# A change to a kernel

A Trainium2 kernel in raw Bass. Each change is traced through the code before it is run; then its result is given, and at the end why.

## The inputs

From the reference program:

~~~python
D_MODEL = 1024
BATCH = 1
SEQ = 512
DEPTH = 1
CHUNK = 64
CONV_CH = D_MODEL
CONV_WIDTH = 31
SG_WIDTH = D_MODEL
SG_HEADS = 8
SG_HEAD_DIM = SG_WIDTH // SG_HEADS
SG_BLOCK = 128
N_GROUPS = 4
EXPERTS_PER_GROUP = 8
N_EXPERTS = N_GROUPS * EXPERTS_PER_GROUP
TOP_K = 2
D_EXPERT = D_MODEL // 2
EXPERT_BLOCK = 256
IN_COLS = 2 * CONV_CH + 2 * SG_WIDTH + 2 * D_MODEL
EPS = 1e-6
N_HEADS_A = 8
HEAD_DIM_A = 64
N_IDX_HEADS = 16
IDX_DIM = 64
TOPK_MAX = 256
N_HEADS_B = 8
QK_NOPE_DIM = 64
QK_ROPE_DIM = 32
V_DIM_B = 64
Q_LORA = 384
KV_LORA = 256
D_MIX = N_HEADS_A * HEAD_DIM_A + N_HEADS_B * V_DIM_B
D_FF = 2816
ROPE_THETA = 10000.0
Q_BLOCK = 128
PROJ_SIZES = (
    N_HEADS_A * HEAD_DIM_A,
    HEAD_DIM_A,
    HEAD_DIM_A,
    N_IDX_HEADS * IDX_DIM,
    IDX_DIM,
    N_IDX_HEADS,
    Q_LORA,
    KV_LORA,
    QK_ROPE_DIM,
)
D_PROJ = sum(PROJ_SIZES)
_drawn_inputs = setup_inputs
def setup_inputs(seed=0):
    out = dict(first_inputs(seed))
    for name, value in second_inputs(seed + 1).items():
        if name != "x":
            out[name + "_2"] = value
    return out
def setup_inputs(seed=0):
    import zlib
    import numpy as np
    out = dict(_drawn_inputs(seed))
    spreads = {}
    factors = {'conv_ln_g': 2.897,
     'sg_ln_g': 3.708,
     'sg_ln_b': 3.307,
     'b_sg': 4.55,
     'b_router_group': 3.818,
     'b_router_expert': 4.312,
     'g_q_lat_2': 5.801,
     'g_kv_lat_2': 3.269,
     'g_ffn2_2': 3.158}
    for name, (base, spread) in spreads.items():
        noise = np.random.default_rng([zlib.crc32(name.encode()), seed]).standard_normal(out[name].shape)
        drawn = base * np.exp(spread * noise) if base else spread * noise
        out[name] = __import__('jax').numpy.asarray(drawn.astype(out[name].dtype))
    for name, factor in factors.items():
        out[name] = (out[name] * factor).astype(out[name].dtype)
    return out
~~~

## The kernel

This version passes the check below. Parts that the changes do not touch are left out, as marked.

~~~python
from contextlib import ExitStack
import numpy as np
import concourse.bass as bass
from concourse import mybir
P = 128
T = 512
TT = T // P
D = 1024
KT = D // P
EPS = 1e-6
CONV_W = 31
PAD = CONV_W - 1
# ... lines 13 to 16 left out
GROUPS, PER_GROUP = 4, 8
EXPERTS = GROUPS * PER_GROUP
D_EXP = 512
TOP = 2
CAP, CAP_BITS = 64, 6
PASSES = (TOP * T) // CAP + EXPERTS
# ... lines 23 to 25 left out
BIG = 1.0e5
# ... lines 27 to 31 left out
NOPE, ROPE, VB = 64, 32, 64
# ... lines 33 to 52 left out
N_UP = 11
# ... lines 54 to 63 left out
K_HALF = 1220
K_CA = 1224
K_SA, K_CBT, K_SB = K_CA + T, K_CA + 2 * T, K_CA + 3 * T
K_N = K_CA + 4 * T
# ... lines 68 to 70 left out
def constants():
# ... lines 72 to 76 left out
    def rotation(starts, half):
        m = np.zeros((P, P), np.float32)
        for s in starts:
            for j in range(half):
                m[s + half + j, s + j] = -1
                m[s + j, s + half + j] = 1
# ... lines 83 to 88 left out
    c[:, K_HALF] = p // CAP
    def angles(dim):
        inv = np.float32(10000.0) ** (-np.arange(0, dim, 2, dtype=np.float32) / np.float32(dim))
        return np.arange(T, dtype=np.float32)[None, :] * inv.astype(np.float32)[:, None]
# ... lines 93 to 102 left out
def program(nc, A, out):
    with ExitStack() as ctx:
# ... lines 105 to 108 left out
        NR = GROUPS + EXPERTS
        const = sb("const", K_N)
# ... lines 111 to 113 left out
        sched = sb("schedule", 2 * PASSES + 3 + EXPERTS, I32)
        e_int = sb("expert_of_pass", 2 * PASSES, I32)
        mix_gain = sb("mix_gain", 8)
        g_cur = [sb(f"gather_now{b}", 1, I32) for b in range(2)]
        s_cur = [sb(f"scatter_now{b}", 1, I32) for b in range(2)]
        pos_i = sb("slot_of_token", TT * TOP, I32)
        row_gain = sb("gathered_row_gain", 8)
        gather_row = sb("gather_row", PASSES + 4, I32)
# ... lines 122 to 124 left out
        raw_ = sb("w_raw", RAW * CK * CN)
# ... lines 126 to 140 left out
        ident, ones = const[:, K_ID:K_ID + P], const[:, K_ONE:K_ONE + P]
# ... lines 142 to 163 left out
        S_LAST = S_END + EXPERTS
        AR = 25600
        with ExitStack() as c1:
            hhi_ = c1.enter_context(nc.sbuf_tensor("h_hi", [P, KT * T], F32R))
            hlo_ = c1.enter_context(nc.sbuf_tensor("h_lo", [P, KT * T], F32R))
            with nc.sbuf_tensor("arena1", [P, AR + 112], F32) as ar1:
                pass
            row_weight, small = ar1[:, AR:AR + PASSES + 4], ar1[:, AR + PASSES + 4:AR + 112]
# ... lines 172 to 220 left out
        y_tok = hx_[:, :].rearrange("p (t j d) -> p t j d", t=TT, j=TOP)
        hot_of = [stat_mean[:, :], stat_std[:, :]]
        token_col = eps_t[:, 1:3]
        xgT = [raw_[:, b * 512:b * 512 + 512].rearrange("p (c m) -> p c m", m=P) for b in range(2)]
# ... lines 225 to 227 left out
        psum = ctx.enter_context(nc.psum_tensor("psum", [P, 8, T], F32))
# ... lines 229 to 235 left out
        w_raw = [sem(f"w_raw{i}") for i in range(RAW)]
# ... lines 237 to 277 left out
        dchain = sem("dve_step")
# ... lines 279 to 312 left out
        def hold_clock(eng, b, n, cols=256):
            for _ in range(n):
                eng.matmul(psum[:, b, 0:cols], ones, const[:, 0:cols], start=True, stop=True)
        def rows_ready(eng, stage, half, t):
            if t < TT - 1:
                eng.wait_ge(x1_r, (TT - 1) * (2 * stage + half) + t + 1)
            else:
                group_read(eng, ROWS_G[stage] + half)
        def turn_half(eng, bt, half, ready=None):
            for t in range(TT):
                if ready is not None:
                    ready(t)
                for k in range(4 * half, 4 * half + 4):
# ... lines 326 to 341 left out
        def square_half(eng, stage, half, ts):
            for t in ts:
                rows_ready(eng, stage, half, t)
                square_row(eng, junk[:, :], rows_tok[:, t, half * HALF:half * HALF + HALF],
                           stat(R_B if half else R_A, t))
# ... lines 347 to 354 left out
        def on_diagonal(eng, scales, n):
            eng.tensor_tensor(diag.rearrange("p (t q) -> p t q", q=P), ident.unsqueeze(1).to_broadcast([P, TT, P]),
                              scales.unsqueeze(2).to_broadcast([P, TT, P]), ALU.mult).then_inc(diag_r, 1)
# ... lines 358 to 443 left out
        def row(name, n):
            src = A[name]
            src = src.rearrange("o h q -> o (h q)") if len(src.shape) == 3 else src
            return src.to_broadcast([P, n])
        def x1_ready(eng, half, t):
            rows_ready(eng, 0, half, t)
# ... lines 450 to 456 left out
        def sp_block1(sp):
            sp.dma_start(const[:, 0:K_UP], A["consts"][:, 0:K_UP]).then_inc(consts_in, 16)
# ... lines 459 to 476 left out
            sp.dma_start(const[:, K_UP:K_N], A["consts"][:, K_UP:K_N]).then_inc(tables_in, 16)
# ... lines 478 to 480 left out
            with nc.allow_non_contiguous_dma(reason="gains in the order of the gathered rows"):
                for h in range(2):
                    sp.dma_start(row_gain[:, :].rearrange("p (c h) -> p h c", h=2)[:, h, :],
# ... lines 484 to 488 left out
            for c in range(18, 48):
                load_in(c)
                if c in (20, 24, 28, 32):
                    r = c - 20
                    sp.wait_ge(pad_r, 4)
                    sp.dma_start(y_dram.rearrange("(p r) d -> p r d", p=P)[:, r:r + 4, :],
                                 junk[:, :].unsqueeze(1).to_broadcast([P, 4, HALF])).then_inc(moe["prepared"], 16)
# ... lines 496 to 528 left out
        def pe_block1(pe):
# ... lines 530 to 596 left out
            for g in range(N_IN):
# ... lines 598 to 609 left out
                if g == 0:
                    pe.wait_ge(lo_r, 1)
                    hold_clock(pe, 0, 2)
# ... lines 613 to 798 left out
        def dve_block1(dve):
# ... lines 800 to 849 left out
            def gate(hs):
                for h in hs:
                    dve.wait_ge(sv_r, h + 1)
                    dve.scalar_tensor_tensor(out=sg_tmp[:, h % 2, :].rearrange("p (t q) -> p t q", q=P),
                                             in0=psum[:, (h + 4) % 8, :].rearrange("p (t q) -> p t q", q=P),
                                             scalar=col("sg_ln_g", h),
                                             in1=bsg[:, h, :].unsqueeze(1).to_broadcast([P, TT, P]), op0=ALU.mult,
# ... lines 857 to 882 left out
            for c in range(2, C_WO + 8):
# ... lines 884 to 906 left out
                if c == 18:
                    dve.wait_ge(wr_in, 64)
                    dve.tensor_tensor(wr, wr, gain_of("norm_ffn_g").unsqueeze(2).to_broadcast([P, KT, NR]),
# ... lines 910 to 946 left out
        def residual_rows(dve, stage, half, used, scale=None, ts=range(TT)):
            g = ROWS_G[stage] + half
            for t in ts:
                if t < TT - 1:
                    dve.wait_ge(row_done, (TT - 1) * (2 * stage + half) + t + 1)
                else:
                    dve.wait_ge(w_used, used)
                rows = rows_tok[:, t, half * HALF:half * HALF + HALF]
                if scale is None:
                    ins = dve.tensor_tensor(rows, bank(g, t), rows, ALU.add)
                else:
                    ins = dve.scalar_tensor_tensor(out=rows, in0=bank(g, t), scalar=scale, in1=rows, op0=ALU.mult,
                                                   op1=ALU.add)
                ins.then_inc(x1_r if t < TT - 1 else evac[g % 2], 1)
        moe = {n: sem("moe_" + n) for n in (
            "h_tok", "h_dram", "scale", "exp_in", "exp", "onehot", "rank", "pos", "table",
            "tables", "x_t", "x", "gu", "act", "prod", "h_t", "h", "y", "pass", "done", "begun", "sums", "drained", "pair", "prepared", "hot", "spread", "gu_half")}
        gathered = [sem(f"moe_gathered{b}") for b in range(2)]
        scattered = [sem(f"moe_scattered{b}") for b in range(2)]
        w_gu = [sem(f"moe_gate_up_in{b}") for b in range(WSLOTS)]
        w_gu2 = [sem(f"moe_gate_up_in_rest{b}") for b in range(WSLOTS)]
        w_dn = [sem(f"moe_down_in{b}") for b in range(WSLOTS)]
        y_in = [sem(f"expert_rows_in{t}") for t in range(TT)]
        idx_r = sem("moe_index_ready")
# ... lines 971 to 977 stand in the diff
            SC[0] += n
            assert SC[0] <= 2560
            t = raw_[:, o:o + n]
            if len(dims) == 2:
                t = t.rearrange("p (a b) -> p a b", b=dims[1])
            if len(dims) == 3:
                t = t.rearrange("p (a b c) -> p a b c", b=dims[1], c=dims[2])
            return t
        lg = scratch(TT, NR)
        g_max, g_sel, g_w, v1, v2, i1, i2, den = (scratch(TT, 1) for _ in range(8))
        token_scale = scratch(TT, 1)
        g_tmp, g_hot = scratch(TT, GROUPS), scratch(TT, GROUPS)
        e_all = scratch(TT, GROUPS, PER_GROUP)
        es, e_tmp, e_hot = scratch(TT, PER_GROUP), scratch(TT, PER_GROUP), scratch(TT, PER_GROUP)
        ex = scratch(TT, GROUPS + 1)
        hot = [scratch(TT, EXPERTS) for _ in range(TOP)]
        hots, place = scratch(TT, EXPERTS), scratch(TT, EXPERTS)
        w_tok = [scratch(TT, 1) for _ in range(TOP)]
        pos_f = scratch(TT, TOP)
        n_tok, n_pass, p_end, p_base = (scratch(EXPERTS) for _ in range(4))
# ... lines 998 to 1003 stand in the diff
        e_of = scratch(PASSES)
        late = raw_[:, 2560:2560 + PASSES * EXPERTS].rearrange("p (n e) -> p n e", e=EXPERTS)
        pos = pos_i[:, :].rearrange("p (t j) -> p t j", j=TOP)
        def iota(n):
            return const[:, K_IOTA:K_IOTA + n]
        def last_pair(eng):
            return eng.value_load(sched[0:1, S_LAST:S_LAST + 1], min_val=EXPERTS - 3, max_val=PASSES - 3) + 1
        def expert_rows(name, e, k):
            src = A[name].rearrange("o e (h p k) n -> (o e) p h k n", p=P, k=k)
            return src[e] if isinstance(e, int) else src[bass.ds(e, 1)].rearrange("o p h k n -> p (o h) k n")
        def load_gate_up(sp, e, b, hs=(0, 1)):
            for h in hs:
                landed = (w_gu, w_gu2)[h]
                for w, name in enumerate(("w_expert_gate", "w_expert_up")):
                    src = A[name].rearrange("o e (h p k) n -> (o e) h p k n", p=P, k=KT // 2)
                    src = src[e, h] if isinstance(e, int) else src[bass.ds(e, 1), h].rearrange("o p k n -> p (o k) n")
                    sp.dma_start(wgu[b][:, w, h * KT // 2:(h + 1) * KT // 2, :], src).then_inc(landed[b], 16)
        def load_down(sp, e, b):
            sp.dma_start(wd[b].rearrange("p (h k) n -> p h k n", h=2), expert_rows("w_expert_down", e, 2)).then_inc(
                w_dn[b], 16)
        def sp_router(sp):
            wv = A["w_router_group"].rearrange("o (k p) e -> p (o k) e", p=P)
            we = A["w_router_expert"].rearrange("o (k p) e -> p (o k) e", p=P)
            with nc.allow_non_contiguous_dma(reason="router weights"):
                sp.dma_start(wr[:, :, 0:GROUPS], wv).then_inc(wr_in, 16)
                sp.dma_start(wr[:, :, GROUPS:NR], we).then_inc(wr_in, 16)
                sp.dma_start(br[:, 0:GROUPS], A["b_router_group"].to_broadcast([P, GROUPS])).then_inc(wr_in, 16)
                sp.dma_start(br[:, GROUPS:NR], A["b_router_expert"].to_broadcast([P, EXPERTS])).then_inc(wr_in, 16)
        def sp_moe(sp):
            sp.wait_ge(w_used, C_WO)
            load_gate_up(sp, 0, 0)
            load_down(sp, 0, 0)
            sp.wait_ge(lo_r, 4 * KT)
            load_gate_up(sp, 1, 1)
            load_down(sp, 1, 1)
            sp.wait_ge(w_used, C_WO + 8)
            load_down(sp, 2, 2)
            for t in range(TT):
                sp.wait_ge(moe["h_tok"], t + 1)
                sp.dma_start(h_dram[2 * P * t:2 * P * (t + 1), :].rearrange("(p h) d -> p (h d)", h=2),
# ... lines 1044 to 1050 stand in the diff
                place = sched[0:1, o:o + 1] if isinstance(i, int) else sched[0:1, bass.ds(o, 1)]
                return sp.value_load(place, min_val=0, max_val=PASSES)
            def next_gate_up(i, b):
                end = end_of(i - 1, b)
                sp.wait_ge(moe["gu_half"], end + 1)
                load_gate_up(sp, i * WSLOTS + b, b % WSLOTS, (0,))
                sp.wait_ge(moe["gu"], end + 1)
                load_gate_up(sp, i * WSLOTS + b, b % WSLOTS, (1,))
            def next_down(i, b):
                sp.wait_ge(moe["pass"], end_of(i - 1, b) + 1)
                load_down(sp, i * WSLOTS + b, b)
            next_gate_up(1, 0)
            with sp.Fori(1, EXPERTS // WSLOTS) as i:
                for b in range(WSLOTS):
                    next_gate_up(i, b + 1)
                    next_down(i, b)
            next_gate_up(EXPERTS // WSLOTS, 1)
            next_down(EXPERTS // WSLOTS, 0)
            next_down(EXPERTS // WSLOTS, 1)
            sp.wait_ge(moe["done"], 1)
            for t in range(TT):
                load_rows(sp, t)
            sp.dma_start(sq_[:, :], A["norm_final_g"].rearrange("(o d) -> o d", o=1).to_broadcast([P, D])).then_inc(tables_in, 16)
        def load_rows(sp, t):
            sp.dma_start(y_tok[:, t, :, :].rearrange("p j d -> p (j d)"),
                         y_dram[2 * TOP * P * t:2 * TOP * P * (t + 1), :].rearrange(
                             "(p r) d -> p (r d)", r=2 * TOP)).then_inc(y_in[t], 16)
# ... lines 1078 to 1086 left out
            for t in range(TT):
                mm = pe.matmul(psum[:, 0, t * 64:t * 64 + NR], xt_part[k % 4][:, t * P:(t + 1) * P], wr[:, k, :],
                               start=(k == 0 and t == 0), stop=(k == KT - 1 and t == TT - 1))
            mm.then_inc(lg_u, 1)
        def pe_moe(pe):
            pe.wait_ge(xt_a, 4)
            for t in range(TT):
                x1_ready(pe, 1, t)
                for k in range(4, KT):
                    mm = pe.transpose(psum[:, k - 3, t * P:(t + 1) * P], x1_tok[:, t, k * P:(k + 1) * P], ident)
                    if t == TT - 1:
                        mm.then_inc(rows_t, 1)
            for k in range(4, KT):
                logits_part(pe, k)
            hold_clock(pe, 7, 8)
            pe.wait_ge(moe["onehot"], 1)
            every = hots.rearrange("p t e -> p (t e)")
            pe.matmul(psum[:, 1, 0:P], const[:, K_UP:K_UP + P], every, start=True, stop=False)
            for t in range(1, TT):
                n = (TT - t) * EXPERTS
# ... lines 1107 to 1117 stand in the diff
                if not isinstance(n, int) or n >= 2:
                    pe.wait_ge(moe["x"], n - 1)
# ... lines 1120 to 1125 stand in the diff
                        if halfway is not None:
                            halfway()
                        pe.wait_ge(w_gu2[w], turns * 32 + 32)
                    for q in range(2):
                        mm = pe.matmul(psum[q * CAP:(q + 1) * CAP, 2 + b, :].rearrange("p (w n) -> p w n", w=2),
                                       xgT[b][:, k % 4, (k // 4) * CAP:(k // 4 + 1) * CAP],
                                       wgu[w][:, :, k, q * 256:(q + 1) * 256], start=(k == 0), stop=(k == KT - 1))
                    if k == KT // 2 - 1:
                        mm.then_inc(moe["gu_half"], 1)
                mm.then_inc(moe["gu"], 1)
            def down(n, b, w):
                for k in range(4):
                    for q in range(2):
                        mm = pe.matmul(psum[q * CAP:(q + 1) * CAP, 6 + b, :],
                                       heT[b][:, k % 2, (k // 2) * CAP:(k // 2 + 1) * CAP],
                                       wd[w][:, k, q * T:(q + 1) * T], start=(k == 0), stop=(k == 3))
                mm.then_inc(moe["pass"], 1)
            def turns_of(n):
                return pe.value_load(sched[0:1, n:n + 1] if isinstance(n, int) else sched[0:1, bass.ds(S_TURN + n, 1)],
                                     min_val=0, max_val=EXPERTS // WSLOTS)
# ... lines 1146 to 1148 left out
            def first_half(n, b, halfway):
                turns, slot = turns_of(n), slot_of(n)
                def gate_up_of(w):
                    pe.wait_ge(w_gu[w], turns * 32 + 32)
                    gate_up(n, b, w, halfway, turns)
# ... lines 1154 to 1169 left out
                def down_of(w):
                    pe.wait_ge(w_dn[w], turns * 16 + 16)
                    down(n, b, w)
                pe.wait_ge(moe["h"], n + 1)
                if not isinstance(n, int) or n >= 2:
                    pe.wait_ge(moe["y"], n - 1)
                with pe.If(slot < 1):
                    down_of(0)
                with pe.Else():
                    with pe.If(slot < 2):
                        down_of(1)
                    with pe.Else():
                        down_of(2)
            def two(i):
                for b in range(2):
                    n = 2 * i + b
                    first_half(n + 1, 1 - b, lambda: turn_h(n, b))
                    turn(n + 2, b)
                    second_half(n, b)
# ... lines 1189 to 1200 stand in the diff
                with pe.If(i * 2 + 2 < total):
                    two(i)
            n = last_pair(pe)
            hold_clock(pe, 5, 9)
            first_half(n + 1, 1, lambda: turn_h(n, 0))
            second_half(n, 0)
            turn_h(n + 1, 1)
            second_half(n + 1, 1)
            def place(t, b):
                for q in range(2):
                    half = slice(q * CAP, q * CAP + CAP)
                    mm = pe.matmul(psum[:, (4 + 2 * t) % 8 + q, :], hot_of[b][half, t * P:t * P + P], y_row[b][half, :],
                                   start=(b == 0), stop=(b == 1))
                if b == 1:
                    mm.then_inc(moe["spread"], 1)
            pe.wait_ge(moe["hot"], 2)
            pe.wait_ge(moe["y"], n + 1)
            for t in (2, 3, 0):
                place(t, 0)
            pe.wait_ge(moe["y"], n + 2)
            place(0, 1)
            place(1, 0)
            for t in range(1, TT):
                place(t, 1)
        def act_moe(act):
            for t in range(TT):
                x1_ready(act, 1, t)
                act.wait_ge(rsq_r, 4 * TT + t)
                act.activation(junk[:, :], x1_tok[:, t, HALF:D], ACT.Square, accum_out=stat(R_B, t)).then_inc(rsq_r, 1)
            for k in (4, 6):
                act.wait_ge(rows_t, 3 * KT + k + 1)
                act.wait_ge(lg_u, k - 3)
                act.activation(xt_part[k % 4], psum[:, k - 3, :], ACT.Copy).then_inc(xt_a, 1)
            act.wait_ge(mean_r, 3)
            act.activation(stat(R_SUM), stat(R_SUM), ACT.Sqrt, bias=eps_col, scale=1.0 / D).then_inc(rroot_r, 1)
            act.wait_ge(moe["scale"], 1)
            for t in range(TT):
                act.activation(h_tok[:, t, :], x1_tok[:, t, :], ACT.Identity, scale=token_scale[:, t, :]).then_inc(
                    moe["h_tok"], 1)
            act.wait_ge(moe["exp_in"], 2)
            act.activation(ex, ex, ACT.Exp).then_inc(moe["exp"], 1)
            def pass2(n, b):
                act.wait_ge(moe["gu"], n + 2)
                if not isinstance(n, int) or n >= 2:
                    act.wait_ge(moe["h_t"], n - 1)
                act.activation(h_sg[b], psum[:, 2 + b, 0:256], ACT.Silu).then_inc(moe["act"], 1)
# ... lines 1247 to 1254 stand in the diff
                with act.If(i * 2 + 2 < total):
                    two(i)
            n = last_pair(act)
            pass2(n + 1, 1)
            def weighted(m, b):
                act.wait_ge(moe["pass"], m + 2)
                act.wait_ge(scattered[b], n * 8)
                act.activation(y_row[b], psum[:, 6 + b, :], ACT.Copy, scale=row_weight[:, bass.ds(m, 1)]).then_inc(moe["y"], 1)
            act.wait_ge(moe["h_t"], n + 2)
            act.activation(heT[1], psum[:, 5, 0:256].rearrange("p (c m) -> p c m", m=P), ACT.Copy).then_inc(moe["h"], 1)
            act.wait_ge(moe["y"], n)
            weighted(n, 0)
            weighted(n + 1, 1)
        def dve_moe(dve):
            dve.wait_ge(tables_in, 48)
            dve.tensor_tensor(both_gains, gain_of("norm_final_g"), gain_of("g_ffn1_2"), ALU.mult).then_inc(gain_r, 1)
            dve.wait_ge(w_lo, C_WO + 8)
            for j in range(TOP):
                dve.tensor_scalar(choice[:, :, j:j + 1], const[:, K_TOK:K_TOK + TT].unsqueeze(2), float(TOP), j - BIG,
                                  ALU.mult, ALU.add)
            dve.tensor_scalar(ids, iota(EXPERTS), -AWAY * (PER_GROUP + 1.0), None, ALU.add)
# ... lines 1276 to 1285 left out
            def bc(t, n):
                return t.to_broadcast([P, TT, n])
            def counts(n):
                return iota(n).unsqueeze(1).to_broadcast([P, TT, n])
            def link(ins):
                dlink(dve, ins)
            def first_max(vals, n, best, where, one_hot, tmp):
                link(dve.tensor_reduce(best, vals, AX.X, ALU.max))
                link(dve.tensor_tensor(tmp, vals, bc(best, n), ALU.is_equal))
                link(dve.scalar_tensor_tensor(out=tmp, in0=tmp, scalar=-AWAY, in1=counts(n), op0=ALU.mult, op1=ALU.add))
                link(dve.tensor_reduce(where, tmp, AX.X, ALU.min))
                link(dve.tensor_tensor(one_hot, tmp, bc(where, n), ALU.is_equal))
            lg_ps = psum[:, 0, 0:TT * 64].rearrange("p (t e) -> p t e", e=64)[:, :, 0:NR]
            dve.wait_ge(moe["scale"], 1)
            link(dve.tensor_tensor(lg, lg_ps, bc(token_scale, NR), ALU.mult))
            link(dve.tensor_tensor(lg, lg, br.unsqueeze(1).to_broadcast([P, TT, NR]), ALU.add))
            gl = lg[:, :, 0:GROUPS]
            first_max(gl, GROUPS, g_max, g_sel, g_hot, g_tmp)
            link(dve.tensor_tensor(e_all, lg[:, :, GROUPS:NR].rearrange("p t (g j) -> p t g j", g=GROUPS),
                                   g_hot.unsqueeze(3).to_broadcast([P, TT, GROUPS, PER_GROUP]), ALU.mult))
            link(dve.tensor_reduce(es, e_all.rearrange("p t g j -> p t j g"), AX.X, ALU.add))
            first_max(es, PER_GROUP, v1, i1, e_hot, e_tmp)
            link(dve.scalar_tensor_tensor(out=es, in0=e_hot, scalar=FAR, in1=es, op0=ALU.mult, op1=ALU.add))
            first_max(es, PER_GROUP, v2, i2, e_hot, e_tmp)
            for j, i_ in enumerate((i1, i2)):
                link(dve.scalar_tensor_tensor(out=i_, in0=g_sel, scalar=float(PER_GROUP), in1=i_, op0=ALU.mult,
                                              op1=ALU.add))
                link(dve.tensor_tensor(hot[j], ids.unsqueeze(1).to_broadcast([P, TT, EXPERTS]), bc(i_, EXPERTS),
                                       ALU.is_equal))
# ... lines 1315 to 1320 stand in the diff
            link(dve.tensor_tensor(den, den, g_w, ALU.mult))
# ... lines 1322 to 1335 stand in the diff
                link(dve.tensor_reduce(pos_f[:, :, j:j + 1], hot[j], AX.X, ALU.add))
            link(dve.tensor_copy(pos, pos_f))
            link(dve.tensor_scalar(e_int[:, 0:NA], pos_i[:, :], CAP - 1, None, ALU.bitwise_and))
            link(dve.tensor_scalar(e_int[:, NA:2 * NA], pos_i[:, :], CAP_BITS, None, ALU.arith_shift_right))
            flat = "p t j -> p (t j)"
            slot_now, pass_now = e_int[:, 0:NA], e_int[:, NA:2 * NA]
            for q in range(P // CAP):
                dve.tensor_tensor(slot_hot[:, :, q * CAP:(q + 1) * CAP], iota(CAP).unsqueeze(1).to_broadcast([P, NA, CAP]),
                                  slot_now.unsqueeze(2).to_broadcast([P, NA, CAP]), ALU.is_equal)
            link(dve.tensor_tensor(pass_hot, iota(NPS).unsqueeze(1).to_broadcast([P, NA, NPS]),
                                   pass_now.unsqueeze(2).to_broadcast([P, NA, NPS]), ALU.is_equal))
            dve.tensor_tensor(held[:, :, 0, :], pass_hot, choice.rearrange(flat).unsqueeze(2).to_broadcast([P, NA, NPS]),
                              ALU.mult)
            for j in range(TOP):
                ins = dve.tensor_tensor(
                    held[:, :, 1, :].rearrange("p (t j) n -> p t j n", j=TOP)[:, :, j, :],
# ... lines 1352 to 1371 stand in the diff
                                          scalar=-float(WSLOTS), in1=e_of, op0=ALU.mult, op1=ALU.add))
            link(dve.memset(sched[:, S_TURN + PASSES:S_TURN + PASSES + 1], (EXPERTS - 1) // WSLOTS))
            link(dve.memset(sched[:, S_SLOT + PASSES:S_SLOT + PASSES + 1], (EXPERTS - 1) % WSLOTS))
# ... lines 1375 to 1387 stand in the diff
            def h_in(n, b):
                dve.wait_ge(moe["h_t"], n + 1)
                dve.tensor_copy(heT[b], psum[:, 4 + b, 0:256].rearrange("p (c m) -> p c m", m=P)).then_inc(moe["h"], 1)
            def weighted(n, b):
                dve.wait_ge(moe["pass"], n + 2)
                if not isinstance(n, int) or n >= 2:
                    dve.wait_ge(scattered[b], (n - b) * 8)
                w = row_weight[:, n:n + 1] if isinstance(n, int) else row_weight[:, bass.ds(n, 1)]
                dve.tensor_scalar(y_row[b], psum[:, 6 + b, :], w, None, ALU.mult).then_inc(moe["y"], 1)
            def pass_(n, b):
                h_in(n, b)
# ... lines 1399 to 1405 stand in the diff
                pass_(b, b)
            total = dve.value_load(sched[0:1, S_END + EXPERTS - 1:S_END + EXPERTS], min_val=EXPERTS, max_val=PASSES)
            with dve.Fori(1, PASSES // 2) as i:
                with dve.If(i * 2 + 2 < total):
                    for b in range(2):
                        pass_(2 * i + b, b)
            n = last_pair(dve)
            h_in(n, 0)
            product(n + 1, 1)
            dve.sem_inc(moe["drained"], 1)
            for t in range(TT):
                sum_rows(dve, t)
        def sum_rows(dve, t):
            dve.wait_ge(y_in[t], 16)
            dve.tensor_tensor(rows_tok[:, t, :], y_tok[:, t, 0, :], rows_tok[:, t, :], ALU.add).then_inc(moe["pair"], 1)
            dve.wait_ge(moe["pair"], 2 * t + 1)
            dve.tensor_tensor(rows_tok[:, t, :], y_tok[:, t, 1, :], rows_tok[:, t, :], ALU.add).then_inc(moe["pair"], 1)
        def sum_last(dve, t):
            dve.wait_ge(moe["spread"], t + 1)
            dve.wait_ge(moe["pair"], 2 * t + 2)
            b = (4 + 2 * t) % 8
            if t < TT - 1:
                dve.tensor_tensor(rows_tok[:, t, :], psum[:, b:b + 2, :].rearrange("p b n -> p (b n)"), rows_tok[:, t, :],
                                  ALU.add).then_inc(moe["sums"], 1)
                return
            for q in range(2):
                cols = slice(q * T, q * T + T)
                dve.tensor_tensor(rows_tok[:, t, cols], psum[:, b + q, :], rows_tok[:, t, cols], ALU.add).then_inc(
                    moe["sums"], 1)
        def pool_moe(pool):
            pool.wait_ge(lg_u, KT)
            pool.memset(ar1[:, 24576:25600], 0.0).then_inc(idx_r, 1)
            pool.wait_ge(moe["tables"], 1)
            pool.wait_ge(moe["h_dram"], 16 * TT)
            def gather(n, b):
# ... lines 1441 to 1447 stand in the diff
                    now = g_cur[b][:, 0:1]
                    pool.tensor_copy(g_cur[b][:, :], g).then_inc(idx_r, 1)
                    pool.wait_ge(idx_r, 4 if isinstance(n, int) and n == 2 else 2 * n - 1)
                pool.sem_inc(moe["begun"], 1)
                pool.indirect_dma_start(xg[b], None, h_dram[:, :], bass.IndirectOffsetOnAxis(ap=now, axis=0),
                                        bounds_check=2 * T - 1, oob_is_err=False).then_inc(gathered[b], 16)
            def scatter(n, b):
                s = scatter_row[:, n:n + 1] if isinstance(n, int) else scatter_row[:, bass.ds(n, 1)]
                if not isinstance(n, int) or n >= 2:
                    pool.wait_ge(scattered[b], (n - b) * 8)
                pool.tensor_copy(s_cur[b][:, :], s).then_inc(idx_r, 1)
                pool.wait_ge(idx_r, 2 * n + 6)
                pool.wait_ge(moe["y"], n + 1)
                pool.sem_inc(moe["begun"], 1)
                pool.indirect_dma_start(y_dram[:, :], bass.IndirectOffsetOnAxis(ap=s_cur[b][:, 0:1], axis=0), y_row[b], None,
                                        bounds_check=2 * TOP * T - 1, oob_is_err=False).then_inc(scattered[b], 16)
# ... lines 1464 to 1472 stand in the diff
                    scatter(2 * i + b, b)
            two(0)
            total = pool.value_load(sched[0:1, S_END + EXPERTS - 1:S_END + EXPERTS], min_val=EXPERTS, max_val=PASSES)
            with pool.Fori(1, PASSES // 2) as i:
                with pool.If(i * 2 + 2 < total):
                    two(i)
            n = last_pair(pool)
            for b in range(2):
                pool.wait_ge(scattered[b], n * 8)
                pool.wait_ge(gathered[b], n * 8 + (32 - 16 * b))
            pool.sem_inc(moe["done"], 1)
            pool.wait_ge(moe["prepared"], 80)
            for b in range(2):
                pool.tensor_copy(token_col[:, b:b + 1], gather_row[:, bass.ds(n + b, 1)]).then_inc(idx_r, 1)
                pool.wait_ge(idx_r, 2 * n + 5 + 2 * b)
                pool.sem_inc(moe["begun"], 1)
                pool.tensor_scalar(hot_of[b], junk[:, :], const[:, K_HALF:K_HALF + 1], token_col[:, b:b + 1], ALU.add,
                                   ALU.is_equal).then_inc(idx_r, 1)
            pool.wait_ge(idx_r, 2 * n + 8)
# ... lines 1492 to 1499 left out
        over_root = stat_std[:, :].unsqueeze(1).to_broadcast([P, 2, T])
        def sp_ffn(sp, j):
# ... lines 1502 to 1523 left out
            if j:
                sp.dma_start(sq_[:, :], A["g_final_2"].rearrange("(o d) -> o d", o=1).to_broadcast([P, D])).then_inc(
                    tables_in, 16)
            for n in range(2 * N_UP):
                half, kp = n // N_UP, n % N_UP
                load_chunk(sp, C_DN[j] + n, (C_DN[j] + n) % RAW,
                           down[:, 2 * kp:2 * kp + 2, half * CN:half * CN + CN])
        def pe_ffn(pe, j):
            if j == 0:
                turn_half(pe, 4, 0, lambda t: pe.wait_ge(moe["sums"], max(t + 1, 2)))
                hold_clock(pe, 0, 2)
# ... lines 1535 to 1541 left out
            for half in range(2):
                g = G_DN[j] + half
                group_read(pe, g - 2)
                for kp in range(N_UP):
                    pe.wait_ge(flo_r, N_UP * j + kp + 1)
                    mul_rows(pe, C_DN[j] + N_UP * half + kp, g, (2 * kp, 2 * kp + 1), each(ahi, FT), each(alo, FT), kp == 0,
                             kp == N_UP - 1)
                    if j == 0 and half == 1 and kp == 1:
# ... lines 1550 to 1718 left out
        rot_of = {"A": const[:, K_RA:K_RA + P], "B": const[:, K_RB:K_RB + P]}
        cos_of = {"A": const[:, K_CA:K_CA + T], "B": const[:, K_CBT:K_CBT + T]}
        sin_of = {"A": const[:, K_SA:K_SA + T], "B": const[:, K_SB:K_SB + T]}
# ... lines 1722 to 1853 left out
        def pe_mix(pe):
# ... lines 1855 to 1945 left out
            hold_clock(pe, 4, 3)
            for u in range(len(units) + 6):
                if u < NB:
                    scores(pe, u)
                    if 1 <= u < 5:
                        hold_clock(pe, 3, 1)
# ... lines 1952 to 1958 left out
            for half in range(2):
                group_read(pe, G_MO + half - 2)
                for k in range(4):
                    if half == 0:
                        pe.wait_ge(mx["lo"], (4, 4, 6, 8)[k])
                    kts = (2 * MO_K[k], 2 * MO_K[k] + 1)
                    mul_rows(pe, C_MO + 4 * half + k, G_MO + half, kts, each(ohi), olo_k, k == 0, k == 3)
                    if half == 1 and k == 0:
                        group_read(pe, G_MO)
                        turn_half(pe, 0, 0)
        def act_mix(act):
# ... lines 1970 to 1982 left out
            def rows_of_kv():
# ... lines 1984 to 1986 left out
                act.activation(wi_tok, kv_ps[:, :, HQ:HQ + HI], ACT.Copy, scale=float(HI * 64) ** -0.5).then_inc(
# ... lines 1988 to 2021 left out
            for h in range(HB):
                act.wait_ge(mx["nope"], h // 2 + 1)
                half = slice(h % 2 * NOPE, h % 2 * NOPE + NOPE)
                act.activation(kB[0:NOPE, h, :], psum[half, h // 2, :], ACT.Copy).then_inc(mx["nope_in"], 1)
# ... lines 2026 to 2031 left out
            for h in range(HB):
                act.wait_ge(mx["nope"], (HB + h) // 2 + 1)
                half = slice(h % 2 * NOPE, h % 2 * NOPE + NOPE)
                act.activation(qB[0:NOPE, h, :], psum[half, h // 2, :], ACT.Copy).then_inc(mx["nope_in"], 1)
# ... lines 2036 to 2065 left out
        def dve_mix(dve):
            dsts = [ar3[:, 2560:4096], ar3[:, 18688:20736], ar3[:, 20736:22784], ar3[:, 4096:6144], ar3[:, 0:2048]]
            def read_group(g):
                dve.wait_ge(w_used, C_MIX + 4 * g + 4)
                b, n = 4 * ((G_MIX + g) % 2), 4 if g else NARROW // P
                dve.tensor_tensor(tiles(dsts[g]), psum[:, b:b + n, :],
                                  stat_std[:, :].unsqueeze(1).to_broadcast([P, n, T]), ALU.mult).then_inc(
# ... lines 2073 to 2123 left out
            triangle = const[:, K_CB + 384:K_CB + 512]
# ... lines 2125 to 2146 left out
            def invert_latents():
                dve.wait_ge(std_r, 2)
                dlink(dve, dve.reciprocal(small[:, LAT:LAT + 2 * TT], small[:, LAT:LAT + 2 * TT]))
                for n in range(2):
                    dve.tensor_tensor(lat_diag[n].rearrange("p (t q) -> p t q", q=P),
                                      ident.unsqueeze(1).to_broadcast([P, TT, P]),
                                      stat(LAT + TT * n).unsqueeze(2).to_broadcast([P, TT, P]), ALU.mult).then_inc(diag_r, 1)
# ... lines 2154 to 2194 left out
            def softmax_in(u):
                kind, h, b = units[u]
                S = P * (b + 1)
                if kind == "B":
                    bias, scale = const[:, K_CB + 384 - P * b:K_CB + 512], float(HQ) ** -0.5
                else:
                    bias, scale = triangle if b == 0 else sc[b], float(HDA) ** -0.5
# ... lines 2202 to 2365 left out
~~~

## The check

Each version is built for the chip and then run in the instruction-level simulator with its race detector on. The run must end, and the outputs must be finite and agree with the reference within bounds. A version can fail by a data race, a semaphore race, a deadlock, NaN or inf, wrong values, a read of memory that it has not written, or a refusal by the build. The simulator fills memory that was never written with NaN and refuses most reads of bytes that still belong to an earlier tile.

## Change 1, to the kernel above

~~~diff
--- before.py
+++ after.py
@@ -971,7 +971,7 @@
         wr_in = sem("router_in")
         h_dram = nc.dram_tensor("normed_rows", (2 * T, HALF), F32, kind="Internal").ap()
         y_dram = nc.dram_tensor("expert_rows", (2 * TOP * T, HALF), F32, kind="Internal").ap()
-        SC = [0]
+        SC = [512]
         def scratch(*dims):
             n = int(np.prod(dims))
             o = SC[0]
@@ -998,6 +998,7 @@
         ids = scratch(EXPERTS)
         NA, NPS = TT * TOP, PASSES + 4
         choice = scratch(TT, TOP)
+        rank_first = scratch(TT, 1)
         held = scratch(NA, 2, NPS)
         slot_hot = sq_[:, :].rearrange("p (a s) -> p a s", s=P)
         pass_hot = stat_mean[:, 0:NA * NPS].rearrange("p (a n) -> p a n", n=NPS)
@@ -1044,7 +1045,7 @@
                              h_tok[:, t, :]).then_inc(moe["h_dram"], 16)
             sp.wait_ge(moe["h_dram"], 16 * TT)
             load_gate_up(sp, 2, 2)
-            sp.wait_ge(moe["tables"], 2)
+            sp.wait_ge(moe["tables"], 4)
             sp.dma_start(junk[:, :], A["consts"][:, K_I2:K_ALL]).then_inc(moe["prepared"], 16)
             def end_of(i, b):
                 o = S_END + WSLOTS * i + b
@@ -1107,11 +1108,10 @@
                 pe.matmul(psum[:, 1, P - n:P], ones, every[:, 0:n], start=False, stop=False)
             mm = pe.matmul(psum[:, 1, P:2 * P], ones, every, start=False, stop=True)
             mm.then_inc(moe["rank"], 1)
-            hold_clock(pe, 7, 13)
+            hold_clock(pe, 7, 3)
             pe.wait_ge(moe["pos"], 1)
-            for a in range(NA):
-                mm = pe.matmul(psum[:, 1, 256:256 + 2 * NPS], slot_hot[:, a, :], held[:, a, :, :].rearrange(
-                    "p f n -> p (f n)"), start=(a == 0), stop=(a == NA - 1))
+            for t in range(TT):
+                mm = pe.matmul(psum[:, 6, 0:TOP], slot_hot[:, t, :], choice[:, t, :], start=(t == 0), stop=(t == TT - 1))
             mm.then_inc(moe["table"], 1)
             def turn(n, b):
                 pe.wait_ge(gathered[b], 16 * (n // 2 + 1) if isinstance(n, int) else n * 8 + (16 - 8 * b))
@@ -1120,6 +1120,14 @@
                 for c in range(4):
                     mm = pe.transpose(psum[:, b, c * P:(c + 1) * P], xg[b].rearrange("p (i c) -> p c i", c=4)[:, c, :], ident)
                 mm.then_inc(moe["x_t"], 1)
+            hold_clock(pe, 7, 16)
+            turn(0, 0)
+            hold_clock(pe, 7, 4)
+            pe.wait_ge(moe["pos"], 2)
+            for a in range(NA):
+                mm = pe.matmul(psum[:, 1, 256:256 + 2 * NPS], slot_hot[:, a, :], held[:, a, :, :].rearrange(
+                    "p f n -> p (f n)"), start=(a == 0), stop=(a == NA - 1))
+            mm.then_inc(moe["table"], 1)
             def gate_up(n, b, w, halfway, turns):
                 for k in range(KT):
                     if k == KT // 2:
@@ -1189,12 +1197,12 @@
             pe.sem_inc(moe["pass"], 1)
             pe.sem_inc(moe["gu"], 1)
             pe.sem_inc(moe["gu_half"], 1)
-            hold_clock(pe, 7, 13)
-            turn(0, 0)
             pe.wait_ge(moe["x"], 1)
             pe.wait_ge(w_gu[0], 32)
-            gate_up(0, 0, 0, lambda: turn(1, 1), 0)
-            pe.wait_ge(moe["tables"], 2)
+            gate_up(0, 0, 0, None, 0)
+            pe.wait_ge(moe["tables"], 3)
+            turn(1, 1)
+            pe.wait_ge(moe["tables"], 4)
             two(0)
             total = pe.value_load(sched[0:1, S_END + EXPERTS - 1:S_END + EXPERTS], min_val=EXPERTS, max_val=PASSES)
             with pe.Fori(1, PASSES // 2) as i:
@@ -1247,8 +1255,8 @@
             def two(i):
                 for b in range(2):
                     pass2(2 * i + b + 1, 1 - b)
+            act.wait_ge(moe["tables"], 4)
             pass2(0, 0)
-            act.wait_ge(moe["tables"], 2)
             two(0)
             total = act.value_load(sched[0:1, S_END + EXPERTS - 1:S_END + EXPERTS], min_val=EXPERTS, max_val=PASSES)
             with act.Fori(1, PASSES // 2) as i:
@@ -1315,6 +1323,8 @@
             dve.tensor_tensor(hots, hot[0], hot[1], ALU.add).then_inc(moe["onehot"], 1)
             dve.tensor_tensor(ex[:, :, 0:GROUPS], gl, bc(g_max, GROUPS), ALU.subtract).then_inc(moe["exp_in"], 1)
             dve.tensor_tensor(ex[:, :, GROUPS:GROUPS + 1], v2, v1, ALU.subtract).then_inc(moe["exp_in"], 1)
+            dve.wait_ge(moe["onehot"], 1)
+            link(dve.tensor_scalar(rank_first, hots[:, :, 0:1], -float(2 * T), float(2 * T), ALU.mult, ALU.add))
             dve.wait_ge(moe["exp"], 1)
             link(dve.tensor_reduce(g_w, ex[:, :, 0:GROUPS], AX.X, ALU.add))
             link(dve.tensor_scalar(den, ex[:, :, GROUPS:GROUPS + 1], 1.0, None, ALU.add))
@@ -1322,14 +1332,23 @@
             link(dve.reciprocal(w_tok[0], den))
             link(dve.tensor_tensor(w_tok[1], w_tok[0], ex[:, :, GROUPS:GROUPS + 1], ALU.mult))
             dve.wait_ge(moe["rank"], 1)
+            half = const[:, K_HALF:K_HALF + 1]
+            ranks = psum[:, 1, 0:TT * EXPERTS].rearrange("p (t e) -> p t e", e=EXPERTS)
+            link(dve.tensor_tensor(rank_first, rank_first, ranks[:, :, 0:1], ALU.add))
+            dve.tensor_tensor(slot_hot[:, 0:TT, :].rearrange("p t (q s) -> p t q s", s=CAP),
+                              iota(CAP).unsqueeze(1).unsqueeze(1).to_broadcast([P, TT, P // CAP, CAP]),
+                              rank_first.unsqueeze(2).to_broadcast([P, TT, P // CAP, CAP]), ALU.is_equal).then_inc(
+                moe["pos"], 1)
             link(dve.tensor_reduce(n_tok, psum[:, 1, P:2 * P].rearrange("p (t e) -> p e t", e=EXPERTS), AX.X, ALU.add))
             full = e_int[:, 0:EXPERTS]
             link(dve.tensor_scalar(full, n_tok, float(CAP - 1), None, ALU.add))
             link(dve.tensor_scalar(full, full, -CAP, None, ALU.bitwise_and))
             link(dve.tensor_scalar(n_pass, full, float(CAP), None, ALU.max))
             link(dve.tensor_tensor_scan(p_end, ones[:, 0:EXPERTS], n_pass, 0.0, ALU.mult, ALU.add))
+            dve.wait_ge(moe["table"], 1)
+            dve.tensor_scalar(g_cur[0][:, 0:1], psum[:, 6, 0:1], BIG, half, ALU.add, ALU.add).then_inc(moe["tables"], 1)
             link(dve.tensor_tensor(p_base, p_end, n_pass, ALU.subtract))
-            link(dve.tensor_tensor(place, psum[:, 1, 0:TT * EXPERTS].rearrange("p (t e) -> p t e", e=EXPERTS),
+            link(dve.tensor_tensor(place, ranks,
                                    p_base.unsqueeze(1).to_broadcast([P, TT, EXPERTS]), ALU.add))
             for j in range(TOP):
                 link(dve.tensor_tensor(hot[j], hot[j], place, ALU.mult))
@@ -1352,20 +1371,26 @@
                     pass_hot.rearrange("p (t j) n -> p t j n", j=TOP)[:, :, j, :],
                     w_tok[j].to_broadcast([P, TT, NPS]), ALU.mult)
             ins.then_inc(moe["pos"], 1)
+            gain_bc = row_gain[:, :].rearrange("p (c h) -> p c h", h=2).unsqueeze(3).to_broadcast([P, 4, 2, CAP])
+            def rows_in(n, b):
+                dve.wait_ge(moe["x_t"], n + 1)
+                dve.tensor_tensor(xgT[b].rearrange("p c (h s) -> p c h s", h=2),
+                                  psum[:, b, :].rearrange("p (c h s) -> p c h s", c=4, h=2), gain_bc, ALU.mult).then_inc(
+                    moe["x"], 1)
+            rows_in(0, 0)
             link(dve.tensor_scalar(p_end, p_end, 1.0 / CAP, None, ALU.mult))
             link(dve.tensor_tensor(late, p_end.unsqueeze(1).to_broadcast([P, PASSES, EXPERTS]),
                                    iota(PASSES).unsqueeze(2).to_broadcast([P, PASSES, EXPERTS]), ALU.is_le))
-            dve.wait_ge(moe["table"], 1)
-            half = const[:, K_HALF:K_HALF + 1]
+            dve.wait_ge(moe["table"], 2)
             slots = psum[:, 1, 256:256 + 2 * NPS].rearrange("p (f n) -> p f n", f=2)
             link(dve.tensor_scalar(scatter_row[:, :], slots[:, 0, :], BIG, None, ALU.add))
             link(dve.tensor_scalar(e_int[:, 0:NPS], scatter_row[:, :], 1, None, ALU.arith_shift_right))
             dve.tensor_scalar(gather_row[:, :], e_int[:, 0:NPS], 2.0, half, ALU.mult, ALU.add).then_inc(moe["tables"], 1)
             link(dve.tensor_scalar(scatter_row[:, :], scatter_row[:, :], 2.0, half, ALU.mult, ALU.add))
-            link(dve.tensor_copy(row_weight[:, :], slots[:, 1, :]))
+            dve.tensor_copy(row_weight[:, :], slots[:, 1, :]).then_inc(moe["tables"], 1)
             link(dve.tensor_reduce(e_of, late, AX.X, ALU.add))
             link(dve.tensor_scalar(e_of, e_of, float(EXPERTS - 1), None, ALU.min))
-            dve.wait_ge(moe["tables"], 1)
+            dve.wait_ge(moe["tables"], 3)
             link(dve.tensor_scalar(e_int[:, 0:PASSES], e_of, 11.0, None, ALU.mult))
             link(dve.tensor_scalar(sched[:, S_TURN:S_TURN + PASSES], e_int[:, 0:PASSES], 5, None, ALU.arith_shift_right))
             link(dve.scalar_tensor_tensor(out=sched[:, S_SLOT:S_SLOT + PASSES], in0=sched[:, S_TURN:S_TURN + PASSES],
@@ -1375,13 +1400,7 @@
             link(dve.tensor_scalar(e_int[:, 0:1], p_end[:, EXPERTS - 1:EXPERTS], -3.0, None, ALU.add))
             link(dve.tensor_scalar(sched[:, S_LAST:S_LAST + 1], e_int[:, 0:1], 1, None, ALU.bitwise_or))
             dve.tensor_copy(sched[:, S_END:S_END + EXPERTS], p_end).then_inc(moe["tables"], 1)
-            dve.wait_ge(moe["tables"], 2)
-            gain_bc = row_gain[:, :].rearrange("p (c h) -> p c h", h=2).unsqueeze(3).to_broadcast([P, 4, 2, CAP])
-            def rows_in(n, b):
-                dve.wait_ge(moe["x_t"], n + 1)
-                dve.tensor_tensor(xgT[b].rearrange("p c (h s) -> p c h s", h=2),
-                                  psum[:, b, :].rearrange("p (c h s) -> p c h s", c=4, h=2), gain_bc, ALU.mult).then_inc(
-                    moe["x"], 1)
+            dve.wait_ge(moe["tables"], 4)
             def product(n, b):
                 dve.wait_ge(moe["act"], n + 1)
                 dve.tensor_tensor(h_sg[b], h_sg[b], psum[:, 2 + b, 256:512], ALU.mult).then_inc(moe["prod"], 1)
@@ -1399,7 +1418,6 @@
                 product(n + 1, 1 - b)
                 rows_in(n + 2, b)
                 weighted(n, b)
-            rows_in(0, 0)
             rows_in(1, 1)
             product(0, 0)
             for b in range(2):
@@ -1441,7 +1459,7 @@
                 if not isinstance(n, int) or n >= 2:
                     pool.wait_ge(moe["x_t"], n - 1)
                 if isinstance(n, int) and n < 2:
-                    now = gather_row[:, n:n + 1]
+                    now = (g_cur[0][:, 0:1], gather_row[:, 1:2])[n]
                     pool.sem_inc(idx_r, 1)
                 else:
                     g = gather_row[:, n:n + 1] if isinstance(n, int) else gather_row[:, bass.ds(n, 1)]
@@ -1464,9 +1482,10 @@
             pool.wait_ge(moe["prepared"], 64)
             pool.wait_ge(idx_r, 1)
             gather(0, 0)
+            pool.wait_ge(moe["tables"], 2)
             gather(1, 1)
             gather(2, 0)
-            pool.wait_ge(moe["tables"], 2)
+            pool.wait_ge(moe["tables"], 4)
             def two(i):
                 for b in range(2):
                     gather(2 * i + 3 + b, 1 - b)
~~~

### Trace

**Step 1. The hunks in order.**
1. `SC = [512]`: every scratch tile moves up 512 columns of `raw_`.
2. `rank_first = scratch(TT, 1)`: four columns after `choice`; `held` and `e_of` shift.
3. `sp_moe` waits `moe["tables"]` at 4, was 2.
4. PE: clock filler 13 to 3; a matmul of `slot_hot[:, t, :]` by `choice` into bank 6 replaces the table matmul.
5. PE: filler, `turn(0, 0)`, `pos` 2, then the table matmul in bank 1, `table` 2.
6. PE: `gate_up(0, 0, 0, None, 0)`, `tables` 3, `turn(1, 1)`, `tables` 4.
7. ACT waits `tables` 4 ahead of `pass2(0, 0)`.
8. DVE: `rank_first` from `hots`.
9. DVE: early `slot_hot`, `pos` 1, `g_cur[0]` from bank 6, `tables` 1.
10. DVE: `rows_in(0, 0)` before the tables; `table` 2; `tables` 2 and 3.
11. DVE: `tables` 4; old `gain_bc` and `rows_in` removed, and the later `rows_in(0, 0)` call.
12. Pool: gather 0 indexes by `g_cur[0]`; `tables` 2 before gather 1; `tables` 4 before scatters.

**Step 2. Does the scratch still fit?** `assert SC[0] <= 2560`. With PASSES = 1024/64 + 32 = 48 and NPS = 52: lg 144; eight columns of 4 make 176; token_scale 180; g_tmp, g_hot 212; e_all 340; es, e_tmp, e_hot 436; ex 456; hot 712; hots, place 968; w_tok 976; pos_f 984; four of 32 make 1112; ids 1144; choice 1152; rank_first 1156; held 832 makes 1988; e_of 2036. Plus 512 is 2548, twelve columns under the assert and under `late` at 2560.

**Step 3. Why move scratch, and does `xgT[0]` hit anything?** `xgT[0]` is `raw_[:, 0:512]`. `rows_in(0, 0)` now writes it while scratch is live, but scratch starts at 512. `xgT[1]` is 512:1024, over lg through part of `hot[0]`; its writer `rows_in(1, 1)` stays after `dve.wait_ge(moe["tables"], 4)`, when those tiles are dead. Columns 2036 to 2548 are new to scratch and hold `held` and `e_of`, written after the rank. The placement of `h_sg`, `heT` and `xt_part` is left out; ACT's first `h_sg` write sits behind `tables` 4, and PE's logits precede the rank, so no printed line reaches scratch too early.

**Step 4. Is the shortcut's arithmetic right?** `rank_first` = 1024 - 1024·hot for expert 0, plus its rank: the rank if routed, at least 1024 otherwise. Expert 0 has `p_base` 0, so slot s of pass 0 is rank s, for s below 64. `slot_hot` compares with `iota(CAP)` in both halves. Shapes: `[P,4,2,64]` from iota with two unit dims and `[P,4,1,1]`; three free dims, legal.

The matmul sums over partitions and t, giving 2·token - BIG in column 0 where the slot is filled and 0 elsewhere. `g_cur[0]` = that + BIG + half = 2·token + half, or 100000 + half. The old route gives scatter 2·token + j, shifted right one, times 2, plus half: the same number, and 50000·2 + half when empty. Both exceed `bounds_check=2 * T - 1`. All are integers below 2^24. More than 64 tokens or none for expert 0 also agree, since `n_pass` is at least CAP. Column 0 of `choice` serves whichever j chose the expert, since the shift drops j.

**Step 5. Operands and links on DVE.** `rank_first` is written after `dve.wait_ge(moe["onehot"], 1)`, the completion of `hots`. The in-place add is linked, with one PSUM input, `ranks`. The PSUM page limits VectorE to one tensor input from PSUM; `half` is a pointer scalar and not counted. The `g_cur[0]` write has the same scalar form as the `gather_row` line.

**Step 6. Could the second `slot_hot` write overtake PE's read of the first?** PE's bank 6 matmuls increment `table` on the last; DVE waits `table` 1 before `g_cur[0]`, which precedes the loop over q. The Trainium skill's TensorE page states matmuls finish in program order, so all four reads are over. Closed.

**Step 7. PSUM banks.** Bank 6: PE passed `x1_ready(pe, 1, t)` for all t, so the row banks were read; its next writer, `down(0, 0, ...)`, waits `h` 1, after the DVE read. While DVE reads bank 1 for `n_tok` and `place`, PE is on 6, 7 and 0. Bank 0 held the logits; `lg` was linked before `onehot`, which PE awaited. The table matmul writes bank 1 only after `pos` 2; `place` was linked earlier than that. DVE then reads bank 0 in `rows_in(0, 0)`. `turn(1, 1)` overwrites bank 1: does it race `slots`? `scatter_row` is linked and the `row_weight` copy itself raises `tables` to 3, which PE awaits. `gate_up(0)` uses bank 2, evacuated before the logits were complete.

**Step 8. Is there a cycle?** DVE `pos` 1; PE `table` 1; DVE `tables` 1; Pool gather 0; PE `turn(0, 0)`, `x_t` 1. DVE meanwhile raises `pos` 2 without needing `x_t`, then `rows_in` takes `x_t` 1 and gives `x` 1. PE takes `pos` 2, gives `table` 2. DVE raises `tables` 2, 3, 4 with no further wait on others. Pool takes `tables` 2 for gather 1; PE, after `x` 1 and `w_gu[0]` 32, takes `tables` 3, `gathered[1]`, then `tables` 4. The weights were loaded by SP before any `tables` wait. No cycle.

**Step 9. `g_cur[0]` reuse.** Gather 2 does `pool.tensor_copy(g_cur[b][:, :], g)` over the offsets of gather 0's DMA. Before it stands `pool.wait_ge(moe["x_t"], n - 1)`, i.e. 1, raised by `turn(0, 0)` after `gathered[0]` 16. The DMA page says the full 16 means landed, so offsets are consumed. `idx_r` still counts memset 1, two sem_incs 3, copy 4: matches the wait at 4.

**Step 10. Does gather 0, now earlier, land on live bytes?** `xg` is defined in left-out lines. The memset of `ar1[:, 24576:25600]`, 2·512 columns, followed by `pool.wait_ge(idx_r, 1)` before gather 0, points to `xg` there, apart from `row_weight` at 25600 and from `sq_`, `stat_mean` and `raw_`.

**Step 11. Counts of `tables` and buffers under them.** DVE alone increments: `g_cur` 1, `gather_row` 2, `row_weight` 3, `sched` 4. `e_int` is overwritten after `tables` 3, past `gather_row`'s read. The other engines that read `sched` (SP, PE, ACT, Pool) wait 4. Pool reads `gather_row` columns 1 and 2 after 2, `scatter_row` after 4. SP's `prepared` fifth DMA now follows `tables` 4, which follows gather 0 and so Pool's wait at 64. `row_gain` loads precede `tables_in` waits at the head of `dve_moe`, the printed lines not showing their semaphore; the move stays after them.

**Step 12. Weighing.** No fault was found. The riskiest new access is the second use of bank 1 and of `g_cur[0]`; `tables` 3 and the `x_t` wait close them. What remains is aliasing in unprinted tile definitions. A pass is forecast.

Verdict before the run: it passes the check (chance of passing: 86 in 100).

### Result

The version passed the check. It also gave the right result on a Trainium2 chip.

## Why change 1 passed

A near version failed with a data race:

~~~text
RaceCondition: Single-core race (core 0)
READ(w_raw) without proper synchronization with prior op WRITE(w_raw) which is DVE instruction #464, but this READ is only synchronized with DVE instructions through #463.
Prior Instruction I-10639 : DVE TensorTensor wait:S[dve_step]>=26 out=[dt.float32@w_raw_set+712:[[4096, 128], [1, 128]]] in=[dt.float32@w_raw_set+456:[[4096, 128], [1, 128]], dt.float32@w_raw_set+584:[[4096, 128], [1, 128]]] op=AluOpType.add  update:S[moe_onehot]++1
[cut]
~~~

From that version to this one:

~~~diff
--- before.py
+++ after.py
@@ -972,5 +972,5 @@
         h_dram = nc.dram_tensor("normed_rows", (2 * T, HALF), F32, kind="Internal").ap()
         y_dram = nc.dram_tensor("expert_rows", (2 * TOP * T, HALF), F32, kind="Internal").ap()
-        SC = [0]
+        SC = [512]
         def scratch(*dims):
             n = int(np.prod(dims))
@@ -1256,6 +1256,6 @@
                 for b in range(2):
                     pass2(2 * i + b + 1, 1 - b)
+            act.wait_ge(moe["tables"], 4)
             pass2(0, 0)
-            act.wait_ge(moe["tables"], 4)
             two(0)
             total = act.value_load(sched[0:1, S_END + EXPERTS - 1:S_END + EXPERTS], min_val=EXPERTS, max_val=PASSES)
@@ -1324,4 +1324,5 @@
             dve.tensor_tensor(ex[:, :, 0:GROUPS], gl, bc(g_max, GROUPS), ALU.subtract).then_inc(moe["exp_in"], 1)
             dve.tensor_tensor(ex[:, :, GROUPS:GROUPS + 1], v2, v1, ALU.subtract).then_inc(moe["exp_in"], 1)
+            dve.wait_ge(moe["onehot"], 1)
             link(dve.tensor_scalar(rank_first, hots[:, :, 0:1], -float(2 * T), float(2 * T), ALU.mult, ALU.add))
             dve.wait_ge(moe["exp"], 1)
~~~

The riskiest place is the early read of `hots` on DVE. `hots` is written by `dve.tensor_tensor(hots, hot[0], hot[1], ALU.add).then_inc(moe["onehot"], 1)`, which is not wrapped in `link`, and neither are the two `ex` subtractions after it, so the `dve_step` chain does not cover it at that read. Before the change, DVE needed no wait for itself there: PE waited on `onehot` for the rank matmul. The new `rank_first` instruction reads `hots[:, :, 0:1]` three DVE instructions later, after the two `ex` subtractions, and `dve.wait_ge(moe["onehot"], 1)` orders it.

The near version lacks that wait. Its message names the write I-10639: an add with inputs at 456 and 584 and output at 712, updating `moe_onehot`. With `SC = [0]` those are `hot[0]`, `hot[1]` and `hots`. The message does not print the reader, likely the `rank_first` instruction; its "only synchronized with DVE instructions through #463" fits the last link ahead of the add.

With that DVE reader, the message rests on this rule: program order alone does not count as synchronization between two conflicting DVE compute instructions. The Trainium skill's VectorE page agrees that a same-engine read after a write is not safe by itself: it has stale reads measured on trn2 between two consecutive DVE ops, though it adds that one intervening DVE op removed them, and here two stand between. Whether the near version would read stale data on a chip was not run.

The other two differing hunks, the scratch offset and ACT's earlier wait, are tied to no printed message.

The trace in hindsight. The forecast was right. Step 5 decided it: "`rank_first` is written after `dve.wait_ge(moe["onehot"], 1)`, the completion of `hots`" is exactly the wait that the near version lacked.

Step 3 is false in one number: "Columns 2036 to 2548 are new to scratch". Without `rank_first` the old scratch ended at 2032, so the new columns are 2032 to 2548. The conclusion is unaffected, and step 2's 2548 recounts correctly; its 456 and 712, and the 584 between them, match the message's offsets. Step 12 named the second use of bank 1 and of `g_cur[0]` as the riskiest access, while the near version's printed fault lay in the read of `hots`.

Steps 3, 7 and 10 rested partly on left-out lines: the places of `h_sg`, `heT` and `xt_part`, the evacuation of the row banks and bank 2, and `xg`, guessed from the memset. The pass settles those aliasing doubts for this run in the simulator, and the chip result was right too.

To carry over. When an instruction is added that reads an earlier result of the same DVE queue, check that something that orders the two, such as a wait on the producer's own increment or on that of a DVE compute instruction after it, or an explicit drain, stands between them, since a producer that signals another semaphore is not itself a `link`.
